# A change to a kernel

A Trainium2 kernel in raw Bass. Each change is traced through the code before it is run; then its result is given, and at the end why.

## The inputs

From the reference program:

~~~python
D_MODEL = 2048
BATCH = 1
SEQ = 128
DEPTH = 1
DEC_BATCH = 1
DEC_SEQ = 256
PAST_LEN = 128
GRID_W = 64
MIX_W = D_MODEL
ML_HEADS = 4
ML_W = MIX_W // 2
ML_DH = ML_W // ML_HEADS
SSM_W = MIX_W - ML_W
SSM_P = 64
SSM_HEADS = SSM_W // SSM_P
SSM_N = 128
SSM_G = 2
SSM_R = SSM_HEADS // SSM_G
CONV_K = 5
CONV_CH = SSM_W + 2 * SSM_G * SSM_N
D_FF = 256 * ((8 * D_MODEL // 3 + 255) // 256)
CHUNK = 128
N_MOD = 9
EPS = 1e-6
COL_SIZES = (ML_W, ML_W, ML_W, ML_W, 2 * ML_HEADS, 2 * ML_HEADS, SSM_W, CONV_CH, 2 * SSM_HEADS)
COL_SPLITS = tuple(sum(COL_SIZES[:i + 1]) for i in range(len(COL_SIZES) - 1))
IN_W = sum(COL_SIZES)
kernel_name = "hybrid_mlstm_ssd_diffusion_step"
_drawn_inputs = setup_inputs
def setup_inputs(seed: int = 0) -> dict:
    key = jax.random.key(seed)
    ks = jax.random.split(key, 26)
    nrm = lambda k, shape, s: jax.random.normal(k, shape, jnp.float32) * s
    dt0 = jnp.exp(jax.random.uniform(ks[13], (DEPTH, 2, SSM_HEADS), jnp.float32, np.log(1e-3), np.log(1e-1)))
    gate_bias = nrm(ks[12], (DEPTH, 2, 2, ML_HEADS), 0.1)
    gate_bias = gate_bias.at[:, 1].add(jnp.linspace(3.0, 6.0, ML_HEADS, dtype=jnp.float32))
    return {
        'x_prompt': nrm(ks[0], (BATCH, SEQ, D_MODEL), 1.0),
        'x_sample': nrm(ks[1], (DEC_BATCH, DEC_SEQ, D_MODEL), 1.0),
        'state_mlstm_C': nrm(ks[2], (DEC_BATCH, DEPTH, 2, ML_HEADS, ML_DH, ML_DH), 0.5),
        'state_mlstm_n': nrm(ks[3], (DEC_BATCH, DEPTH, 2, ML_HEADS, ML_DH), 0.5),
        'state_mlstm_m': nrm(ks[4], (DEC_BATCH, DEPTH, 2, ML_HEADS), 1.0),
        'state_ssm': nrm(ks[5], (DEC_BATCH, DEPTH, 2, SSM_HEADS, SSM_P, SSM_N), 0.5),
        'c': nrm(ks[6], (DEC_BATCH, D_MODEL), 1.0),
        'c_ctx': nrm(ks[7], (D_MODEL,), 1.0),
        'w_ada': nrm(ks[8], (DEPTH, D_MODEL, N_MOD * D_MODEL), D_MODEL ** -0.5),
        'b_ada': nrm(ks[9], (DEPTH, N_MOD * D_MODEL), 0.02),
        'norm_g': 1.0 + nrm(ks[10], (DEPTH, 6, D_MODEL), 0.05),
        'w_in': nrm(ks[11], (DEPTH, D_MODEL, IN_W), D_MODEL ** -0.5),
        'gate_bias': gate_bias,
        'dt_bias': dt0 + jnp.log(-jnp.expm1(-dt0)),
        'a_log': jnp.log(jax.random.uniform(ks[14], (DEPTH, 2, SSM_HEADS), jnp.float32, 1.0, 16.0)),
        'd_skip': 1.0 + nrm(ks[15], (DEPTH, SSM_HEADS), 0.1),
        'conv_w': nrm(ks[16], (DEPTH, CONV_K, CONV_CH), CONV_K ** -0.5),
        'conv_b': nrm(ks[17], (DEPTH, CONV_CH), 0.02),
        'ml_norm_g': 1.0 + nrm(ks[18], (DEPTH, ML_W), 0.05),
        'ssm_norm_g': 1.0 + nrm(ks[19], (DEPTH, SSM_W), 0.05),
        'w_out': nrm(ks[20], (DEPTH, MIX_W, D_MODEL), MIX_W ** -0.5),
        'ffn_w_gate': nrm(ks[21], (DEPTH, 2, D_MODEL, D_FF), D_MODEL ** -0.5),
        'ffn_w_up': nrm(ks[22], (DEPTH, 2, D_MODEL, D_FF), D_MODEL ** -0.5),
        'ffn_w_down': nrm(ks[23], (DEPTH, 2, D_FF, D_MODEL), D_FF ** -0.5),
    }
def setup_inputs(seed=0):
    import zlib
    import numpy as np
    out = dict(_drawn_inputs(seed))
    spreads = {}
    factors = {}
    for name, (base, spread) in spreads.items():
        noise = np.random.default_rng([zlib.crc32(name.encode()), seed]).standard_normal(out[name].shape)
        drawn = base * np.exp(spread * noise) if base else spread * noise
        out[name] = __import__('jax').numpy.asarray(drawn.astype(out[name].dtype))
    for name, factor in factors.items():
        out[name] = (out[name] * factor).astype(out[name].dtype)
    return out
~~~

## The kernel

This version passes the check below. Parts that the changes do not touch are left out, as marked.

~~~python
from contextlib import ExitStack
import concourse.bass as bass
from concourse import mybir
ALU = mybir.AluOpType
ACT = mybir.ActivationFunctionType
F32 = mybir.dt.float32
F32R = mybir.dt.float32r
P = 128
D = 2048
KT = D // P
TOK_P, TOK_S = 128, 256
TOK = TOK_P + TOK_S
# ... lines 13 to 26 left out
N_MOD = 9
# ... lines 28 to 35 left out
PK, PC = 4, 256
PW = PK * PC
NR, NS, AHEAD = 8, 4, 3
U = KT // PK
FFN_IT = D_FF // 512
DOWN = D // PC
ADA_T = N_MOD * KT
ADA_FIRST = KT
# ... lines 44 to 56 stand in the diff
    if part == "tail":
        return [("d", 0, q) for q in range(DOWN)]
# ... lines 59 to 70 stand in the diff
    START_PIECES, ffn_pieces(0, "first"), (FFN_IT - 1) * ffn_pieces(0, "loop"), ffn_pieces(0, "tail"),
    (U + (XBC_T // 2) * U) * [("w", 0, 0)], SSM_PIECES, (HEADS // 2) * PAIR * [("w", 0, 0)], (D // PC) * U * [("w", 0, 0)],
    ffn_pieces(1, "first"), (FFN_IT - 1) * ffn_pieces(1, "loop"), ffn_pieces(1, "tail"))]
FFN1, LOOP1, TAIL1, P_GATES, P_SSM, P_HEADS, P_OUT, FFN2, LOOP2, TAIL2, TOTAL = [
# ... lines 75 to 84 stand in the diff
        n += bool(test(p))
# ... lines 86 to 95 stand in the diff
MASKED = -1e30
STEPS = ((0, 0), (0, 1), (1, 0), (2, 1), (2, 0), (1, 1))
N_STATE = 4
FIRST_VISIT = (0, 2, 3)
ADA_START = [ADA_FIRST // 2 * (v % 2) + v // 2 for v in range(ADA_FIRST)]
# ... lines 101 to 119 left out
        kind, hh = rest[:2]
# ... lines 121 to 130 left out
def at(const, i, per):
    return const if i is None else i * per + const
def of_piece(table, p, i, per, each=1):
    if i is None:
        return each * table[p]
    step = table[p + per] - table[p]
    assert per == PAIR or table[p + 2 * per] - table[p + per] == step
    return at(each * table[p], i, each * step)
class Tally:
    def __init__(self, eng, sem):
        self.eng, self.sem, self.n, self.i, self.per = eng, sem, 0, None, 0
    def enter(self, i, per):
        self.start, self.i, self.per = self.n, i, per
# ... lines 144 to 146 left out
    def link(self, ins):
        ins.then_inc(self.sem, 1)
        self.n += 1
        self.eng.wait_ge(self.sem, at(self.n, self.i, self.per))
def hybrid_step(nc, A):
    with ExitStack() as ctx:
        def sb(name, shape, dt=F32):
            return ctx.enter_context(nc.sbuf_tensor(name, shape, dt))
        def sem(name):
            return ctx.enter_context(nc.semaphore(name))
        xT = sb("xT", [P, KT, TOK])
        xn_hi = sb("xn_hi", [P, KT, TOK], F32R)
        xn_lo = sb("xn_lo", [P, KT, TOK], F32R)
        y = sb("y", [P, KT, TOK])
        hid_hi = sb("hid_hi", [P, 4, TOK], F32R)
        hid_lo = sb("hid_lo", [P, 4, TOK], F32R)
        w_raw = sb("w_raw", [P, NR, PW])
        w_hi = sb("w_hi", [P, NS, PW], F32R)
        w_lo = sb("w_lo", [P, NS, PW], F32R)
        idn = sb("idn", [P, P])
        ones = sb("ones", [P, P])
        maskneg = sb("maskneg", [P, 2, P])
        vecT = sb("vecT", [P, 432])
# ... lines 170 to 175 stand in the diff
        gcol = sb("gcol", [P, 16])
        dsk = sb("dsk", [P, SSM_H])
        dbc = sb("dbc", [P, P])
        small = sb("small", [P, 32])
        stats = sb("stats", [P, NCH, 6])
        AM = sb("AM", [P, 43 * 256])
        AX = xT[:, :, :].rearrange("p k t -> p (k t)")
        psum = [ctx.enter_context(nc.psum_tensor(f"bank{b}", [P, 512], F32)) for b in range(8)]
        def am(kb, n):
            return AM[:, int(kb * 256):int(kb * 256) + n]
        def ax(kb, n):
            return AX[:, int(kb * 256):int(kb * 256) + n]
        sq = am(16, 2 * TOK).rearrange("p (s t) -> p s t", s=2)
        std = am(19, TOK)
        xt = am(20.5, 2 * TOK).rearrange("p (s t) -> p s t", s=2)
        hn = am(23.5, 2 * TOK).rearrange("p (s t) -> p s t", s=2)
        sg = am(27, 2 * TOK).rearrange("p (s t) -> p s t", s=2)
        hidf = am(30, 2 * TOK).rearrange("p (s t) -> p s t", s=2)
        sq_acc = hidf[:, 0, :]
# ... lines 195 to 202 stand in the diff
        r_u, r_e, r_lw, r_d, r_q, r_sp, r_cs, r_Q, r_E, r_W, r_T4, r_li, r_t = rows
        r_P = ax(22.5, TOK)
        cols = am(15.25, 4 * NCH * P).rearrange("p (q c r) -> p q c r", q=4, c=NCH)
        C_Q, C_E, C_W, C_T = range(4)
        xs_tok = am(0, NCH * SSM_W).rearrange("p (c n) -> p c n", c=NCH)
        bm_tok = am(12, NCH * SSM_G * SSM_N).rearrange("p (c n) -> p c n", c=NCH)
        bcT = am(21.25, 4 * TOK).rearrange("p (s t) -> p s t", s=4)
        cv = am(27.25, 2 * TOK).rearrange("p (s t) -> p s t", s=2)
        cvs = am(30.25, 2 * TOK).rearrange("p (s t) -> p s t", s=2)
        ST = am(33.5, 2 * SSM_W).rearrange("p (d n) -> p d n", d=2)
        seg = ax(0, 8 * P).rearrange("p (h t) -> p h t", h=8)
        xdt = ax(4, GRP_W)
        xte = ax(6, GRP_W)
        cbs = ax(8, P)
        stt_ = ax(8.5, GRP_W)
        s_out = ax(10.5, GRP_W)
        s_raw = ax(12.5, 2 * 8 * P).rearrange("p (d j n) -> p d j n", d=2, j=8)
# ... lines 220 to 231 left out
        hset = [head_set(am(0, HS_N)), head_set(ax(0, HS_N))]
        cst = [am(21.25 + 4.25 * s, 2 * 2 * VW).rearrange("p (d k n) -> p d k n", d=2, k=2) for s in range(2)]
        mrow = am(29.75, 2 * TOK).rearrange("p (d t) -> p d t", d=2)
        ex = am(32.75, P)
        sT = am(33.25, P)
        ti = am(33.75, VW)
        num = am(34.85, VW)
        wk = am(35.95, DH)
        hacc = am(37, NCH * DH).rearrange("p (c n) -> p c n", c=NCH)
        c_out = am(40, 2 * VW).rearrange("p (k n) -> p k n", k=2)
        sigo = [ax(15.2 + 3 * s, 2 * TOK).rearrange("p (k t) -> p k t", k=2) for s in range(2)]
# ... lines 243 to 249 stand in the diff
        vec_tr, vec_ready, c_ready = sem("vec_tr"), sem("vec_ready"), sem("c_ready")
        xt_tr, xT_ready = sem("xt_tr"), sem("xT_ready")
        sq_added_pool = sem("sq_added_pool")
        sq_ready, sq_added, ss_mm, std_ready, xt_done = sem("sq_ready"), sem("sq_added"), sem("ss_mm"), sem("std_ready"), sem("xt_done")
        hn_ready, xn_hi_ready, xn_lo_ready = sem("hn_ready"), sem("xn_hi_ready"), sem("xn_lo_ready")
        silu_ready, hid_ready = sem("silu_ready"), sem("hid_ready")
        hid_hi_ready, hid_lo_ready = sem("hid_hi_ready"), sem("hid_lo_ready")
        y_zeroed, y_done, u_ready = sem("y_zeroed"), sem("y_done"), sem("u_ready")
        x_updated, x_updated_dve = sem("x_updated"), sem("x_updated_dve")
        out_tr, out_ready_dve, out_ready_act, out_stored = sem("out_tr"), sem("out_ready_dve"), sem("out_ready_act"), sem("out_stored")
        x_spilled, x_back = sem("x_spilled"), sem("x_back")
        gw_ready, gate_read, dve_row, act_row, gates_done = sem("gw_ready"), sem("gate_read"), sem("dve_row"), sem("act_row"), sem("gates_done")
        cols_tr, cols_ready, dec_mm, dec_ready, m_stored = sem("cols_tr"), sem("cols_ready"), sem("dec_mm"), sem("dec_ready"), sem("m_stored")
        conv_done, conv_silu, conv_tr, tok_ready = sem("conv_done"), sem("conv_silu"), sem("conv_tr"), sem("tok_ready")
        sr_loaded, st_tr, st_ready = sem("sr_loaded"), sem("st_tr"), sem("st_ready")
        ss_bc, ss_cb, ss_seg, ss_exp, ss_x = sem("ss_bc"), sem("ss_cb"), sem("ss_seg"), sem("ss_exp"), sem("ss_x")
        ss_wd, ss_wp, ss_y, ss_int, ss_yacc = sem("ss_wd"), sem("ss_wp"), sem("ss_y"), sem("ss_int"), sem("ss_yacc")
        ss_tmp, ss_ypool, ss_stm, ss_state, s_stored = sem("ss_tmp"), sem("ss_ypool"), sem("ss_stm"), sem("ss_state"), sem("s_stored")
        yt_tr, yt_ready = sem("yt_tr"), sem("yt_ready")
        qkv_ready, og_ready, z_silu, z_done = sem("qkv_ready"), sem("og_ready"), sem("z_silu"), sem("z_done")
        kv_tr, kv_tok, row_ready, m_bc, v_ones = sem("kv_tr"), sem("kv_tok"), sem("row_ready"), sem("m_bc"), sem("v_ones")
        c_loaded = [sem(f"c_loaded{s}") for s in range(2)]
        m_seg, m_exp, m_qk, m_s, m_num, m_int = sem("m_seg"), sem("m_exp"), sem("m_qk"), sem("m_s"), sem("m_num"), sem("m_int")
        m_ti, m_h, m_wk, m_upd, m_c, m_cstored = sem("m_ti"), sem("m_h"), sem("m_wk"), sem("m_upd"), sem("m_c"), sem("m_cstored")
        h_var, h_std, h_norm, h_tr, mix_ready, ms_scaled = sem("h_var"), sem("h_std"), sem("h_norm"), sem("h_tr"), sem("mix_ready"), sem("ms_scaled")
        def wait_lo(eng, p, i=None, per=0):
            if pool_splits(p):
                eng.wait_ge(w_lo_pool, of_piece(N_POOL, p, i, per))
            else:
                eng.wait_ge(w_lo_dve, of_piece(N_DVE, p, i, per))
        def wait_pe(eng, p, i=None, per=0):
            eng.wait_ge(pe_piece, of_piece(N_PE, p, i, per))
        def wait_raw(eng, p, i=None, per=0):
            eng.wait_ge(raw_loaded[p % NR], at(16 * (p // NR + 1), i, 16 * per // NR))
# ... lines 284 to 297 left out
        for name, count in (("x0", KT), ("y1", KT), ("x1", KT), ("ssm", KT // 2), ("y2", KT), ("x2", KT), ("y3", KT)):
# ... lines 299 to 312 left out
        SQ_ORDER = list(SQ)
        SSM_STEPS = [(g, c, d, n) for g in range(SSM_G) for n, (c, d) in enumerate(STEPS)]
        def ssm_before(n):
            return (sum(1 for x in SSM_STEPS[:n] if x[1]), sum(1 for x in SSM_STEPS[:n] if x[3] < N_STATE))
        def step_of(n, i):
            base = ((FFN1, LOOP1), (FFN2, LOOP2))[n][i is not None]
            return 0 if i is None else FFN_PER[n], [
                (base + j, *piece) for j, piece in enumerate(ffn_pieces(n, "first" if i is None else "loop"))]
        def tail_of(n):
            return (TAIL1, TAIL2)[n]
        def ada_unit(k, i):
# ... lines 324 to 339 stand in the diff
                    dst = w_raw[:, p % NR, :].rearrange("p (k n) -> p k n", k=PK)
                    sp.dma_start(dst, src).then_inc(raw_loaded[p % NR], 16)
                def block_of(w, c0, q):
                    return w[:, PK * q:PK * q + PK, bass.ds(c0, PC)]
                def ffn_step(n, i):
                    per, pieces = step_of(n, i)
                    f0 = 0 if i is None else i * 512 + 512
                    u0 = ada_unit(0, i) if i is None else i * ADA_STEP + ada_unit(0, i)
                    for p, kind, s, q in pieces:
                        if kind == "a":
                            src = block_of(w_ada, (u0 + s) * PC, q)
                        elif kind == "d":
                            src = w_down[n][:, bass.ds(i * PK, PK), PC * q:PC * q + PC]
                        else:
                            src = block_of(w_gate[n] if kind == "g" else w_up[n], f0 + PC * s, q)
# ... lines 355 to 361 left out
                for v, unit in enumerate(ADA_START):
                    if v == 2:
                        sp.dma_start(x_tok[:, 0, :], A["x_prompt"][0]).then_inc(x_loaded, 16)
                        sp.dma_start(x_tok[:, 1:3, :], A["x_sample"][0].rearrange("(c p) n -> p c n", p=P)).then_inc(x_loaded, 16)
# ... lines 366 to 368 left out
                sp.wait_ge(gw_ready, 1)
# ... lines 370 to 384 left out
                for kk in range(KT // 4):
                    for c in range(NCH):
                        n = NCH * kk + c
                        sp.wait_ge(out_ready_act if n % 2 else out_ready_dve, n // 2 + 1)
                        dst = A["y_prompt"][0] if c == 0 else A["y_sample"][0, P * (c - 1):P * c]
                        sp.dma_start(dst[:, 512 * kk:512 * kk + 512], out_tok[:, c, 512 * kk:512 * kk + 512]).then_inc(out_stored, 16)
                sp.wait_ge(out_stored, 16 * NCH * (KT // 4))
                sp.wait_ge(s_stored, 16 * 2 * SSM_G)
                sp.wait_ge(m_cstored, 32 * 2 * HEADS)
                sp.wait_ge(m_stored, 32)
            @block.tensor
            def _(pe):
# ... lines 397 to 401 left out
                def unit_piece(p, q, b0, i=None, per=0, fresh=None):
                    wait_lo(pe, p, i, per)
                    if fresh is not None:
                        pe.wait_ge(xn_lo_ready, fresh + PK * (q + 1))
                    for f in range(2):
                        for k in range(PK):
# ... lines 408 to 438 stand in the diff
                    pe.wait_ge(sq_ready, base + k + 1)
                    if k == 0 and base:
                        pe.wait_ge(std_ready, SQ_ORDER.index(name))
                    pe.matmul(SUM_BANK[:, 0:TOK], ones[:, :], sq[:, (base + k) % 2, :], start=(k == 0),
                              stop=(k == count - 1)).then_inc(ss_mm, 1)
                def added_sum(name):
                    base, count = SQ[name]
                    pe.wait_ge(*SQ_USED[base + count - 1])
                    if base:
                        pe.wait_ge(std_ready, SQ_ORDER.index(name))
                    pe.matmul(SUM_BANK[:, 0:TOK], ones[:, :], sq_acc, start=True, stop=True).then_inc(ss_mm, 1)
                pe.wait_ge(const_ready, 1)
                def vectors(blocks):
                    for r in blocks:
                        n, col = VEC_ROWS[r]
                        last = pe.transpose(psum[4][:, col:col + n], vec_rows[0:n, r, :], idn[0:n, 0:n])
                    last.then_inc(vec_tr, 1)
                pe.wait_ge(cond_loaded, 32)
                vectors((4,))
# ... lines 458 to 467 stand in the diff
                            vectors((0, 1, 2, 3))
                        if first_tile(v, q, 4) == KT - 1:
                            added_sum("x0")
                        t = first_tile(v, q)
                        if t is None:
# ... lines 473 to 475 left out
                        if t >= 2:
                            pe.wait_ge(xT_ready, t - 1)
# ... lines 478 to 484 stand in the diff
                        wait_lo(pe, p, i, FFN_PER[n])
                        if j == 0:
# ... lines 487 to 489 left out
                        for f in range(2):
                            bank = (4 if j % 2 else 2) + f
                            for k in range(PK):
                                last = product(psum[bank][:, 0:TOK], slot(p), k * PC + f * P, hid_hi[:, k, :],
                                               hid_lo[:, k, :], k == 0, k == PK - 1)
                        last.then_inc(pe_piece, 1)
                    def step(i):
                        per, pieces = step_of(n, i)
                        first = i is None
# ... lines 499 to 504 stand in the diff
                            read = 4 * (FFN_IT * n + (0 if first else 1)) + 2 * s
                            if kind == "g" and q == 0 and read:
                                pe.wait_ge(silu_ready, at(read, i, 4))
                            if kind == "u" and q == 0 and (s or first) and read:
                                pe.wait_ge(hid_ready, at(read, i, 4))
                            if kind == "u" and q == 0 and not first:
# ... lines 511 to 513 left out
                            else:
                                fresh = KT * (3 if n else 0) if first and (kind, s) == ("g", 0) else None
                                unit_piece(p, q, 0 if kind == "g" else 2, i, per, fresh)
                            if pending is not None:
                                ada_columns(pending, i)
                                pending = None
                    step(None)
# ... lines 521 to 557 left out
                pe.matmul(psum[2][:, 0:P], ones[:, :], r_t[:, 0:P], start=True, stop=True).then_inc(dec_mm, 1)
                pe.wait_ge(sr_loaded, 32)
                for n in range(4):
# ... lines 561 to 563 left out
                    for j in range(4):
                        last = pe.transpose(psum[half][:, P * j:P * j + P], s_raw[:, d, 4 * half + j, :], idn[:, :])
# ... lines 566 to 568 left out
                for n, (g, c, d, step) in enumerate(SSM_STEPS):
# ... lines 570 to 577 left out
                    for h in range(8):
                        r = ROW_SS[d] + 8 * g + h
                        pe.matmul(psum[4 + h // 4][:, P * (h % 4):P * (h % 4) + P], idn[:, r:r + 1].broadcast_to((P, P)),
# ... lines 581 to 588 stand in the diff
                    pe.wait_ge(ss_x, n + 1)
                    if n:
                        pe.wait_ge(ss_yacc, n)
# ... lines 592 to 599 left out
                    if step < N_STATE:
# ... lines 601 to 603 left out
                                             start=True, stop=True)
                        else:
                            for j in range(4):
# ... lines 607 to 613 stand in the diff
                    if t >= 2:
                        pe.wait_ge(yt_ready, t - 1)
                    for c in range(NCH):
                        last = pe.transpose(psum[4 + t % 2][:, P * c:P * c + P], yacc[:, c, P * t:P * t + P], idn[:, :])
# ... lines 618 to 621 left out
                with pe.Fori(0, HEADS // 2) as i:
                    def kv_transposes(hh):
# ... lines 624 to 626 left out
                        for n, src in enumerate((kT, vT)):
# ... lines 628 to 678 left out
                    for j, (col, hh, q) in enumerate(PAIR_ORDER):
                        unit = j // U
                        if q == 0 and unit >= 2:
                            if unit < 8:
                                pe.wait_ge(qkv_ready, at(2 * (unit - 1), i, 12))
                            else:
                                pe.wait_ge(og_ready, at(2 * (unit - 7), i, 4))
# ... lines 686 to 712 left out
            def _(act):
# ... lines 714 to 717 left out
                def make_hi(p, i=None, per=0):
                    wait_raw(act, p, i, per)
                    if M_OF[p] >= NS:
                        wait_pe(act, p - NS if per == PAIR else MAIN[M_OF[p] - NS], i, per)
                    act.activation(w_hi[:, slot(p), :], w_raw[:, p % NR, :], ACT.Copy).then_inc(w_hi_ready, 1)
# ... lines 723 to 730 left out
                def hi_of(src, ready, first):
                    for k in range(KT):
                        act.wait_ge(ready, first + k + 1)
                        act.activation(xn_hi[:, k, :], src(k), ACT.Copy).then_inc(xn_hi_ready, 1)
                def ffn(n):
# ... lines 736 to 747 left out
                    def step(i):
# ... lines 749 to 767 left out
                for n, (rows, block_, src) in enumerate((
# ... lines 769 to 775 left out
                    act.dma_start(vec_rows[rows[0]:rows[1], block_, :], src).then_inc(vec_loaded, 16)
                act.wait_ge(vec_ready, 1)
                act.activation(cT[:, :, 0], vecT[:, V_CCTX:V_CCTX + KT], ACT.Silu).then_inc(c_ready, 1)
                act.activation(cT[:, :, 1], vecT[:, V_C:V_C + KT], ACT.Silu).then_inc(c_ready, 1)
# ... lines 780 to 872 left out
                with act.Fori(0, HEADS // 2) as i:
# ... lines 874 to 878 left out
                    def b(hh, n):
                        c, d = STEPS[n]
                        if c:
# ... lines 882 to 884 left out
                            act.activation(ti, psum[6][:, 0:VW], ACT.Copy, scale=cols[:, C_E, c, bass.ds(row, 1)]).then_inc(m_ti, 1)
# ... lines 886 to 949 left out
            def _(dve):
# ... lines 951 to 956 left out
                def make_lo(p, i=None, per=0):
                    dve.wait_ge(w_hi_ready, of_piece(N_HI, p, i, per))
# ... lines 959 to 993 left out
                def post_norm(stage, name):
# ... lines 995 to 998 left out
                    def add_odd(k):
                        dve.wait_ge(u_ready, KT * stage + k + 1)
                        dve.tensor_tensor(xT[:, k, :], xT[:, k, :], y[:, k, :], ALU.add).then_inc(x_updated_dve, 1)
                    for k in range(KT):
                        for grp, (t0, t1) in enumerate(GROUPS):
                            last = dve.scalar_tensor_tensor(out=y[:, k, t0:t1], in0=y[:, k, t0:t1], scalar=coefG[:, k, grp:grp + 1],
                                                            in1=ROOT_BANK[:, t0:t1], op0=ALU.mult, op1=ALU.mult)
# ... lines 1006 to 1009 left out
                def add_square(name, k):
                    base, count = SQ[name]
                    dve.wait_ge(sq_ready, base + k + 1)
                    if k == 0:
                        dve.tensor_copy(sq_acc, sq[:, (base + k) % 2, :]).then_inc(sq_added, 1)
# ... lines 1015 to 1052 stand in the diff
                    def add_down(p, j, it, i=None, per=0):
                        wait_pe(dve, p, i, per)
                        for f in range(2):
                            t = 2 * j + f
                            if it or i is not None:
# ... lines 1058 to 1060 left out
                            dve.tensor_tensor(y[:, t, :], y[:, t, :], psum[(4 if j % 2 else 2) + f][:, 0:TOK], ALU.add).then_inc(y_done, 1)
# ... lines 1062 to 1068 left out
                            dve.tensor_tensor(hidf[:, f, :], sg[:, f, :], psum[2 + f][:, 0:TOK], ALU.mult).then_inc(hid_ready, 1)
                    def step(i):
                        per, pieces = step_of(n, i)
# ... lines 1072 to 1080 stand in the diff
                                add_down(p, q, 0, i, per)
                            if kind == "u" and q == U - 1:
                                hidden(p, 0 if i is None else 1, s, i, per)
                            if pending is not None:
                                ada_store(pending, i)
                                pending = None
                    dve.wait_ge(y_zeroed, n + 1)
                    step(None)
                    with dve.Fori(0, FFN_IT - 1) as i:
                        step(i)
                    name = "y3" if n else "y1"
                    for j in range(DOWN):
# ... lines 1093 to 1096 left out
                        else:
                            add_square(name, 2 * j - 2)
# ... lines 1099 to 1104 stand in the diff
                def first_tiles(pair):
                    dve.wait_ge(ada_done, 2 * pair + 2)
                    norm_coefs(0, 2 * pair, 2)
                    for k in (2 * pair, 2 * pair + 1):
                        scaled(0, k)
# ... lines 1110 to 1123 stand in the diff
                            dve.tensor_copy(vecT[:, c0:c1], psum[4][:, c0:c1])
                        dve.tensor_copy(vecT[:, V_BADA:V_CCTX], psum[4][:, V_BADA:V_CCTX]).then_inc(vec_ready, 1)
                        dve.wait_ge(vec_ready, 2)
                    if v == PAIR_AT:
                        dve.wait_ge(xT_ready, KT)
# ... lines 1129 to 1134 stand in the diff
                dve.wait_ge(ada_done, UNIT_SSM)
                post_norm(0, "y1")
# ... lines 1137 to 1140 left out
                def gate_part(m):
                    if m == 0:
                        wait_pe(dve, P_GATES + U - 1)
                        dve.wait_ge(cols_loaded, 16 * N_COLS)
                        dve.wait_ge(x_spilled, 16)
                        dve.tensor_scalar(r_u, psum[0][:, 0:TOK], gcol[:, 0:1], gcol[:, 1:2], ALU.add, ALU.mult).then_inc(gate_read, 1)
                        dve.tensor_scalar(r_li, psum[1][:, 0:TOK], gcol[:, 2:3], None, ALU.add).then_inc(gate_read, 1)
                        dve.wait_ge(gate_read, 2)
                        dve.scalar_tensor_tensor(out=r_t, in0=r_u, scalar=-1.0, in1=r_u, op0=ALU.mult, op1=ALU.max).then_inc(dve_row, 1)
                    if m == 1:
                        dve.wait_ge(act_row, 1)
                        dve.tensor_scalar(r_d, r_e, 1.0, None, ALU.add).then_inc(dve_row, 1)
# ... lines 1153 to 1187 left out
                    if m == 4:
# ... lines 1189 to 1198 left out
                        dve.tensor_scalar(r_t[:, 0:P], idn[:, :], gcol[:, 12:13], None, ALU.mult).then_inc(gates_done, 1)
# ... lines 1200 to 1249 left out
                dve.tensor_copy(dbc[:, :], psum[2][:, 0:P]).then_inc(dec_ready, 1)
                for n in range(4):
                    d, half = divmod(n, 2)
                    dve.wait_ge(st_tr, n + 1)
                    dve.tensor_copy(ST[:, d, GRP_W * half:GRP_W * half + GRP_W], psum[half][:, :]).then_inc(st_ready, 1)
# ... lines 1255 to 1260 stand in the diff
                    return v.rearrange("p (h q) -> p h q", q=SSM_P)
                for n, (g, c, d, step) in enumerate(SSM_STEPS):
# ... lines 1263 to 1268 left out
                    for h in range(8):
                        last = dve.scalar_tensor_tensor(out=seg[:, h, :], in0=psum[4 + h // 4][:, P * (h % 4):P * (h % 4) + P],
                                                        scalar=cols[:, C_Q, c, r0 + h:r0 + h + 1], in1=maskneg[:, d, :],
                                                        op0=ALU.add, op1=ALU.add)
                    last.then_inc(ss_seg, 1)
                    if n:
                        ada_store(UNIT_SSM + n - 1)
# ... lines 1276 to 1282 stand in the diff
                        dve.wait_ge(ss_ypool, carried)
# ... lines 1284 to 1290 stand in the diff
                                          ALU.mult).then_inc(ss_tmp, 1)
                    if step < N_STATE:
                        if c:
                            link(dve.tensor_tensor(heads_of(stt_), heads_of(ST[:, d, mine]), by_head(dbc[:, r0:r0 + 8]), ALU.mult))
                            dve.wait_ge(ss_stm, states + 1)
                            dve.tensor_tensor(ST[:, d, mine], stt_, psum[6][:, :], ALU.add).then_inc(ss_state, 1)
                        else:
                            dve.wait_ge(ss_stm, states + 1)
                            stored = 2 * g + step
# ... lines 1300 to 1302 left out
                ada_store(ADA_T // 2 - 1)
                for p in range(P_SSM - AHEAD, P_SSM):
                    split(p)
                dve.wait_ge(ada_done, ADA_T // 2)
# ... lines 1307 to 1310 left out
                with dve.Fori(0, HEADS // 2) as i:
# ... lines 1312 to 1318 left out
                    def start(hh):
                        for d in range(2):
                            row = i * 2 + (ROW_ML[d] + hh)
                            dve.tensor_scalar(mrow[:, d, :], r_P, idn[:, bass.ds(row, 1)], None, ALU.mult).then_inc(row_ready, 1)
                    def a(hh, n):
# ... lines 1324 to 1329 left out
                        dve.scalar_tensor_tensor(out=ex, in0=psum[4 + d][:, P * c:P * c + P], scalar=cols[:, C_Q, c, bass.ds(row, 1)],
                                                 in1=maskneg[:, d, :], op0=ALU.add, op1=ALU.add).then_inc(m_seg, 1)
# ... lines 1332 to 1334 left out
                    def b(hh, n):
# ... lines 1336 to 1350 left out
                        else:
                            dve.scalar_tensor_tensor(out=hacc[:, c, :], in0=num[:, 0:DH], scalar=small[:, 1:2], in1=hacc[:, c, :],
                                                     op0=ALU.mult, op1=ALU.add).then_inc(m_h, 1)
# ... lines 1354 to 1438 left out
            def _(pool):
# ... lines 1440 to 1445 left out
                def make_lo(p, i=None, per=0):
                    pool.wait_ge(w_hi_ready, of_piece(N_HI, p, i, per))
                    pool.tensor_tensor(w_lo[:, slot(p), :], w_raw[:, p % NR, :], w_hi[:, slot(p), :].bitcast(F32),
                                       ALU.subtract).then_inc(w_lo_pool, 1)
                def lo_of(done, src, tiles=range(KT)):
                    for k in tiles:
                        pool.wait_ge(xn_hi_ready, done + k + 1)
                        pool.tensor_tensor(xn_lo[:, k, :], src(k), xn_hi[:, k, :].bitcast(F32), ALU.subtract).then_inc(xn_lo_ready, 1)
                def update(stage):
                    for k in range(0, KT, 2):
                        pool.wait_ge(u_ready, KT * stage + k + 1)
                        pool.tensor_tensor(xT[:, k, :], xT[:, k, :], y[:, k, :], ALU.add).then_inc(x_updated, 1)
                def ffn(n):
# ... lines 1459 to 1464 left out
                    def step(i):
                        per, pieces = step_of(n, i)
                        for p, kind, s, q in pieces:
                            if kind != "a":
                                split(p, i, per)
                            if kind == "u" and q == U - 1:
                                hid_lo_part(0 if i is None else 1, s, i)
                    step(None)
                    with pool.Fori(0, FFN_IT - 1) as i:
                        step(i)
# ... lines 1475 to 1482 left out
                        last = pool.tensor_copy(gw_pad[:, :, dst:dst + n], gw_small[:, :, src:src + n])
                    last.then_inc(gw_ready, 1)
# ... lines 1485 to 1491 stand in the diff
                link(pool.memset(gcol[0:32, 1:2], -1.0))
                link(pool.memset(gcol[64:96, 1:2], -1.0))
# ... lines 1494 to 1500 left out
                for k in range(KT):
# ... lines 1502 to 1504 left out
                    else:
                        pool.wait_ge(sq_added_pool, k)
                        pool.tensor_tensor(sq_acc, sq_acc, sq[:, k % 2, :], ALU.add).then_inc(sq_added_pool, 1)
# ... lines 1508 to 1527 left out
                for n, (g, c, d, step) in enumerate(SSM_STEPS):
# ... lines 1529 to 1545 left out
                    if c:
                        pool.wait_ge(ss_tmp, carried + 1)
                        pool.wait_ge(ss_yacc, n + 1)
                        pool.tensor_tensor(yacc[:, c, mine], yacc[:, c, mine], ytmp, ALU.add).then_inc(ss_ypool, 1)
# ... lines 1550 to 1600 left out
~~~

## The check

Each version is built for the chip and then run in the instruction-level simulator with its race detector on. The run must end, and the outputs must be finite and agree with the reference within bounds. A version can fail by a data race, a semaphore race, a deadlock, NaN or inf, wrong values, a read of memory that it has not written, or a refusal by the build. The simulator fills memory that was never written with NaN and refuses most reads of bytes that still belong to an earlier tile.

## Change 1, to the kernel above

~~~diff
--- before.py
+++ after.py
@@ -44,13 +44,12 @@
 ADA_STEP = 4
 ADA_SSM = ADA_T // 2 - ADA_FIRST - ADA_STEP * FFN_IT
 PAIR_AT = 9
-def spread(main, ada, m0, m1):
-    out, done = [], 0
-    for m, piece in enumerate(main):
-        upto = min(max(m + 1 - m0, 0), m1 - m0) * len(ada) // (m1 - m0)
-        out += ada[done:upto] + [piece]
-        done = upto
-    return out
+SPREAD_END = "amamamm"
+def spread(main, ada, part):
+    body = 2 * "aam" + 6 * "am" + 2 * SPREAD_END if part == "first" else "mmmam" + 5 * SPREAD_END
+    main, ada = list(main), list(ada)
+    assert body.count("m") == len(main) and body.count("a") == len(ada)
+    return [(ada if kind == "a" else main).pop(0) for kind in body]
 def ada_units(n):
     return [("a", k, q) for k in range(n) for q in range(U)]
 def ffn_pieces(n, part):
@@ -59,12 +58,10 @@
     main = [(kind, s, q) for kind, s in (("g", 0), ("d", 0), ("u", 0), ("g", 1), ("u", 1)) if kind != "d" or part == "loop"
             for q in range(DOWN if kind == "d" else U)]
     if n == 0:
-        return spread(main, ada_units(ADA_STEP), len(main) - ADA_STEP * U, len(main))
+        return spread(main, ada_units(ADA_STEP), part)
     return main
-def start_on_dve(v, q):
-    return q >= (U // 2 if v < PAIR_AT else U - 1)
-SSM_PIECES = [("p" if q < U - 1 else "a", n, q) for n in range(ADA_SSM) for q in range(U)]
-START_PIECES = [("a" if start_on_dve(v, q) else "p", v, q) for v in range(ADA_FIRST) for q in range(U)]
+SSM_PIECES = ada_units(ADA_SSM)
+START_PIECES = ada_units(ADA_FIRST)
 PAIR = 2 * 5 * U
 FFN_PER = [len(ffn_pieces(n, "loop")) for n in range(2)]
 _PHASES = [[k for k, _, _ in part] for part in (
@@ -75,10 +72,10 @@
     sum(len(x) for x in _PHASES[:n + 1]) for n in range(len(_PHASES))]
 P_XBC = P_GATES + U
 KINDS = [k for part in _PHASES for k in part]
-MAIN = [p for p, k in enumerate(KINDS) if k not in "ap"]
+MAIN = [p for p, k in enumerate(KINDS) if k != "a"]
 M_OF = {p: m for m, p in enumerate(MAIN)}
 def pool_splits(p):
-    return p < P_GATES or M_OF[p] % 4 == 3
+    return M_OF[p] < AHEAD or M_OF[p] % 4 == 3
 def counts(test):
     out, n = [], 0
     for p in range(TOTAL):
@@ -86,10 +83,9 @@
         out.append(n)
     return out
 N_HI = counts(lambda p: p in M_OF)
-N_PE = counts(lambda p: KINDS[p] != "a")
+N_PE = counts(lambda p: True)
 N_DVE = counts(lambda p: p in M_OF and not pool_splits(p))
 N_POOL = counts(lambda p: p in M_OF and pool_splits(p))
-N_ADA = counts(lambda p: KINDS[p] == "a")
 ROW_ML = (0, 64)
 ROW_SS = (32, 96)
 SCAN = ((0, 64), (64, 128))
@@ -170,6 +166,7 @@
         modT = sb("modT", [P, ADA_T, 2])
         cT = sb("cT", [P, KT, 2])
         ada_row = sb("ada_row", [P, PC])
+        sel = sb("sel", [P, 2])
         coefA = sb("coefA", [P, KT, 2])
         coefG = sb("coefG", [P, KT, 2])
         eps = sb("eps", [P, 1])
@@ -195,8 +192,6 @@
         x_tok = y[:, :, :].rearrange("p k t -> p (k t)").rearrange("p (c n) -> p c n", c=NCH)
         vec_rows = am(20.5, 5 * P).rearrange("p (s n) -> p s n", s=5)
         out_tok = am(0, NCH * D).rearrange("p (c n) -> p c n", c=NCH)
-        ada_acc = am(33, 4 * PC).rearrange("p (e g n) -> p e g n", e=2, g=2)
-        ada_acc_ssm = ax(16.5, 4 * PC).rearrange("p (e g n) -> p e g n", e=2, g=2)
         gw_small = am(37, KT * 48).rearrange("p (k n) -> p k n", k=KT)
         gw_pad = am(0, KT * PC).rearrange("p (k n) -> p k n", k=KT)
         rows = [ax(1.5 * r, TOK) for r in range(13)]
@@ -243,7 +238,7 @@
         x_wait = nc.dram_tensor("x_wait", (P, KT * TOK), F32).ap()
         raw_loaded = [sem(f"raw_loaded{s}") for s in range(NR)]
         w_hi_ready, w_lo_dve, w_lo_pool, pe_piece = sem("w_hi_ready"), sem("w_lo_dve"), sem("w_lo_pool"), sem("pe_piece")
-        ada_sum, ada_acc_ready, ada_row_ready = sem("ada_sum"), sem("ada_acc_ready"), sem("ada_row_ready")
+        ada_clear, ada_row_ready = sem("ada_clear"), sem("ada_row_ready")
         ada_cols, ada_done = sem("ada_cols"), sem("ada_done")
         const_ready, pool_step, dve_step = sem("const_ready"), sem("pool_step"), sem("dve_step")
         x_loaded, cond_loaded, vec_loaded, cols_loaded, gw_loaded = sem("x_loaded"), sem("cond_loaded"), sem("vec_loaded"), sem("cols_loaded"), sem("gw_loaded")
@@ -324,16 +319,14 @@
             return ADA_FIRST + k + (0 if i is None else ADA_STEP)
         UNIT_SSM = ADA_T // 2 - ADA_SSM
         SUM_BANK, ROOT_BANK = psum[0], psum[5]
-        def ada_places(unit):
-            return (ada_acc_ssm, psum[0], psum[1]) if unit >= UNIT_SSM else (ada_acc, psum[6], psum[7])
+        def ada_bank(unit):
+            return psum[(0 if unit >= UNIT_SSM else 6) + unit % 2]
         with nc.Block() as block:
             @block.sync
             def _(sp):
                 def load(p, src, i=None, per=0):
                     old = p - NR
                     if old >= 0 and KINDS[old] == "a":
-                        sp.wait_ge(ada_sum, of_piece(N_ADA, old, i, per, 2 * PK))
-                    elif old >= 0 and KINDS[old] == "p":
                         wait_pe(sp, old, i, per)
                     elif old >= 0:
                         wait_lo(sp, old, i, per)
@@ -408,31 +401,24 @@
                             last = product(psum[b0 + f][:, 0:TOK], slot(p), k * PC + f * P, xn_hi[:, PK * q + k, :],
                                            xn_lo[:, PK * q + k, :], q == 0 and k == 0, q == U - 1 and k == PK - 1)
                     last.then_inc(pe_piece, 1)
-                def ada_piece(p, q, unit):
-                    acc, rows, columns = ada_places(unit)
-                    wait_raw(pe, p)
-                    if q == 0 and unit and unit != UNIT_SSM:
-                        pe.wait_ge(ada_row_ready, rows_before(unit))
+                def ada_piece(p, q, unit, i=None, per=0):
+                    wait_raw(pe, p, i, per)
+                    if q == 0:
+                        if unit in (0, 1):
+                            pe.wait_ge(ada_clear, 1)
+                        elif unit in (UNIT_SSM, UNIT_SSM + 1):
+                            pe.wait_ge(ada_clear, 2)
+                        if unit >= 2:
+                            pe.wait_ge(ada_done, at(unit - 1, i, ADA_STEP))
                     for k in range(PK):
-                        last = pe.matmul(rows[0:2, 0:PC], cT[:, PK * q + k, :], w_raw[:, p % NR, k * PC:k * PC + PC],
-                                         start=(q == 0 and k == 0), stop=(KINDS[p + 1] == "a" and k == PK - 1))
+                        last = pe.matmul(ada_bank(unit)[32 * k:32 * k + 2, 0:PC], cT[:, PK * q + k, :],
+                                         w_raw[:, p % NR, k * PC:k * PC + PC], start=(q == 0), stop=(q == U - 1))
                     last.then_inc(pe_piece, 1)
-                def rows_before(unit):
-                    return unit if unit <= ADA_FIRST else ADA_FIRST + unit - UNIT_SSM
-                def ada_columns(unit, i=None, shared=False):
-                    acc, rows, columns = ada_places(unit)
-                    pe.wait_ge(ada_acc_ready, at(unit + 1, i, ADA_STEP))
-                    if shared:
-                        pe.wait_ge(ada_row_ready, rows_before(unit) + 1)
-                    if unit:
-                        pe.wait_ge(ada_done, at(unit, i, ADA_STEP))
+                def ada_columns(unit, i=None):
+                    pe.wait_ge(ada_row_ready, at(unit + 1, i, ADA_STEP))
                     for f in range(2):
-                        if shared:
-                            pe.matmul(columns[:, 2 * f:2 * f + 2], ada_row[:, P * f:P * f + P], idn[:, 0:2], start=(f == 0), stop=False,
-                                      skip_group_check=True)
-                        for g in range(2):
-                            last = pe.matmul(columns[:, 2 * f + g:2 * f + g + 1], acc[:, 0, g, P * f:P * f + P], ones[:, 0:1],
-                                             start=(not shared and f == 0 and g == 0), stop=True, skip_group_check=True)
+                        last = pe.matmul(ada_bank(unit)[:, PC + 2 * f:PC + 2 * f + 2], ada_row[:, P * f:P * f + P], sel[:, :],
+                                         start=True, stop=True)
                     last.then_inc(ada_cols, 1)
                 def square_sum(name, k):
                     base, count = SQ[name]
@@ -458,10 +444,9 @@
                 pe.wait_ge(c_ready, 2)
                 for v in range(ADA_FIRST):
                     for q in range(U):
-                        if not start_on_dve(v, q):
-                            ada_piece(U * v + q, q, v)
-                        if v and not start_on_dve(v, q) and start_on_dve(v, q + 1):
-                            ada_columns(v - 1, shared=True)
+                        ada_piece(U * v + q, q, v)
+                        if v and q == 1:
+                            ada_columns(v - 1)
                         if v == 0 and q == U - 1:
                             pe.wait_ge(vec_loaded, 16 * N_VEC)
                             pe.wait_ge(vec_ready, 1)
@@ -478,7 +463,7 @@
                         for c in range(NCH):
                             last = pe.transpose(psum[2 + t % 2][:, P * c:P * c + P], x_tok[:, c, P * t:P * t + P], idn[:, :])
                         last.then_inc(xt_tr, 1)
-                ada_columns(ADA_FIRST - 1, shared=True)
+                ada_columns(ADA_FIRST - 1)
                 def ffn(n):
                     tiles_before = KT * (FFN_IT * n) + (KT if n else 0)
                     def down_piece(p, j, it, i=None):
@@ -499,6 +484,7 @@
                         pending = None
                         for p, kind, s, q in pieces:
                             if kind == "a":
+                                ada_piece(p, q, ada_unit(s, i), i, per)
                                 if q == U - 1:
                                     pending = ada_unit(s, i)
                                 continue
@@ -581,8 +567,8 @@
                                   r_P[:, tok], start=True, stop=True)
                     pe.matmul(psum[6][:, 0:P], bcT[:, g, tok], bcT[:, 2 + g, tok], start=True, stop=True).then_inc(ss_bc, 1)
                     if n:
-                        ada_columns(UNIT_SSM + n - 1, shared=True)
-                    for q in range(U - 1):
+                        ada_columns(UNIT_SSM + n - 1)
+                    for q in range(U):
                         ada_piece(P_SSM + U * n + q, q, UNIT_SSM + n)
                     pe.wait_ge(ss_wd, n + 1)
                     pe.wait_ge(ss_wp, n + 1)
@@ -607,7 +593,7 @@
                                 last = pe.matmul(psum[6][:, P * j:P * j + P], xte[:, P * j:P * j + P],
                                                  bm_tok[:, 0, SSM_N * g:SSM_N * g + SSM_N], start=True, stop=True)
                         last.then_inc(ss_stm, 1)
-                ada_columns(ADA_T // 2 - 1, shared=True)
+                ada_columns(ADA_T // 2 - 1)
                 pe.wait_ge(ss_yacc, len(SSM_STEPS))
                 pe.wait_ge(ss_ypool, ssm_before(len(SSM_STEPS))[0])
                 for t in range(KT // 2):
@@ -1015,38 +1001,17 @@
                     else:
                         dve.wait_ge(*SQ_USED[base + k - 1])
                         dve.tensor_tensor(sq_acc, sq_acc, sq[:, (base + k) % 2, :], ALU.add).then_inc(sq_added, 1)
-                def ada_piece(p, q, unit, i=None, per=0):
-                    sums = ada_places(unit)[0]
-                    wait_raw(dve, p, i, per)
-                    first = not (q and KINDS[unit_piece_before(p)] == "a")
-                    if first and unit:
+                def ada_rows_out(p, unit, i=None, per=0):
+                    wait_pe(dve, p, i, per)
+                    if unit:
                         dve.wait_ge(ada_cols, at(unit, i, ADA_STEP))
-                    steps = 2 * PK * (N_ADA[p] - 1)
-                    per_steps = 0 if i is None else 2 * PK * (N_ADA[p + per] - N_ADA[p])
-                    for k in range(PK):
-                        for g in range(2):
-                            w, c = w_raw[:, p % NR, PC * k:PC * k + PC], cT[:, PK * q + k, g:g + 1]
-                            acc = sums[:, k % 2, g, :]
-                            if first and k < 2:
-                                step = dve.tensor_scalar(acc, w, c, None, ALU.mult)
-                            else:
-                                dve.wait_ge(ada_sum, at(steps - 3, i, per_steps))
-                                step = dve.scalar_tensor_tensor(out=acc, in0=w, scalar=c, in1=acc, op0=ALU.mult, op1=ALU.add)
-                            step.then_inc(ada_sum, 1)
-                            steps += 1
-                    if q == U - 1:
-                        dve.wait_ge(ada_sum, at(steps, i, per_steps))
-                        dve.tensor_tensor(sums[:, 0, :, :], sums[:, 0, :, :], sums[:, 1, :, :], ALU.add).then_inc(ada_acc_ready, 1)
-                def unit_piece_before(p):
-                    return next(x for x in range(p - 1, -1, -1) if KINDS[x] in "ap")
-                def ada_rows_out(unit):
-                    dve.tensor_copy(ada_row[0:2, :], ada_places(unit)[1][0:2, 0:PC]).then_inc(ada_row_ready, 1)
+                    dve.tensor_copy(ada_row[:, :], ada_bank(unit)[:, 0:PC]).then_inc(ada_row_ready, 1)
                 def ada_store(unit, i=None, t0=None):
                     dve.wait_ge(ada_cols, at(unit + 1, i, ADA_STEP))
                     if t0 is None:
                         t0 = 2 * unit if i is None else i * (2 * ADA_STEP) + 2 * unit
                     bias = vecT[:, bass.ds(t0 + V_BADA, 2)].unsqueeze(2).broadcast_to((P, 2, 2))
-                    dve.tensor_tensor(modT[:, bass.ds(t0, 2), :], ada_places(unit)[2][:, 0:4].rearrange("p (f g) -> p f g", f=2),
+                    dve.tensor_tensor(modT[:, bass.ds(t0, 2), :], ada_bank(unit)[:, PC:PC + 4].rearrange("p (f g) -> p f g", f=2),
                                       bias, ALU.add).then_inc(ada_done, 1)
                 def ffn(n):
                     tiles_before = KT * (FFN_IT * n) + (KT if n else 0)
@@ -1072,9 +1037,9 @@
                         pending = None
                         for p, kind, s, q in pieces:
                             if kind == "a":
-                                ada_piece(p, q, ada_unit(s, i), i, per)
                                 if q == U - 1:
                                     pending = ada_unit(s, i)
+                                    ada_rows_out(p, pending, i, per)
                                 continue
                             split(p, i, per)
                             if kind == "d":
@@ -1099,6 +1064,9 @@
                             add_square(name, 2 * j - 1)
                     add_square(name, KT - 2)
                     add_square(name, KT - 1)
+                for bank in range(2):
+                    last = dve.memset(psum[6 + bank][:, :], 0.0)
+                last.then_inc(ada_clear, 1)
                 dve.wait_ge(vec_tr, 1)
                 dve.tensor_copy(vecT[:, V_CCTX:V_CCTX + 32], psum[4][:, V_CCTX:V_CCTX + 32]).then_inc(vec_ready, 1)
                 dve.wait_ge(c_ready, 2)
@@ -1110,14 +1078,8 @@
                     for k in (2 * pair, 2 * pair + 1):
                         modulated(0, k)
                 for v in range(ADA_FIRST):
-                    for q in range(U):
-                        if start_on_dve(v, q):
-                            ada_piece(U * v + q, q, v)
-                        elif start_on_dve(v, q + 1):
-                            if v:
-                                ada_store(v - 1, t0=2 * ADA_START[v - 1])
-                            wait_pe(dve, U * v + q)
-                            ada_rows_out(v)
+                    if v:
+                        ada_store(v - 1, t0=2 * ADA_START[v - 1])
                     if v == 0:
                         dve.wait_ge(vec_tr, 2)
                         for c0, c1 in ((0, 124), (128, 188)):
@@ -1129,6 +1091,7 @@
                         inverse_root("x0")
                     if v >= PAIR_AT:
                         first_tiles(v - PAIR_AT)
+                    ada_rows_out(U * v + U - 1, v)
                 ada_store(ADA_FIRST - 1, t0=2 * ADA_START[-1])
                 first_tiles(KT // 2 - 1)
                 ffn(0)
@@ -1255,6 +1218,9 @@
                 dve.wait_ge(cols_ready, 4)
                 dve.wait_ge(dec_ready, 1)
                 dve.wait_ge(st_ready, 4)
+                for bank in range(2):
+                    last = dve.memset(psum[bank][:, :], 0.0)
+                last.then_inc(ada_clear, 1)
                 def by_head(v, n=8):
                     return v.unsqueeze(2).broadcast_to((P, n, SSM_P))
                 def heads_of(v):
@@ -1276,7 +1242,6 @@
                     dve.wait_ge(ss_exp, n + 1)
                     dve.wait_ge(ss_cb, n + 1)
                     dve.tensor_tensor(seg[:, 0:4, :], seg[:, 0:4, :], cbs.unsqueeze(1).broadcast_to((P, 4, P)), ALU.mult).then_inc(ss_wd, 1)
-                    ada_piece(P_SSM + U * n + U - 1, U - 1, UNIT_SSM + n)
                     dve.wait_ge(ss_y, n + 1)
                     dve.wait_ge(ss_x, n + 1)
                     if carried:
@@ -1284,7 +1249,7 @@
                     if n:
                         dve.wait_ge(ss_yacc, n)
                     dve.tensor_tensor(yacc[:, c, mine], yacc[:, c, mine], psum[7][:, :], ALU.add).then_inc(ss_yacc, 1)
-                    ada_rows_out(UNIT_SSM + n)
+                    ada_rows_out(P_SSM + U * n + U - 1, UNIT_SSM + n)
                     if c:
                         dve.wait_ge(ss_int, carried + 1)
                         dve.tensor_tensor(heads_of(ytmp), heads_of(psum[6][:, :]), by_head(cols[:, C_E, c, r0:r0 + 8]),
@@ -1485,7 +1450,9 @@
                 link(pool.memset(idn[:, :], 0.0))
                 link(pool.affine_select(out=idn[:, :], in_=idn[:, :], compare_op=ALU.not_equal, fill=1.0, base=0,
                                         pattern=[[-1, P]], channel_multiplier=1))
-                link(pool.memset(ada_row[:, :], 0.0))
+                link(pool.tensor_tensor(sel[:, :], idn[:, 0:2], idn[:, 32:34], ALU.add))
+                link(pool.tensor_tensor(sel[:, :], sel[:, :], idn[:, 64:66], ALU.add))
+                link(pool.tensor_tensor(sel[:, :], sel[:, :], idn[:, 96:98], ALU.add))
                 link(pool.memset(ones[:, :], 1.0))
                 link(pool.memset(gcol[:, :], 0.0))
                 link(pool.memset(gcol[:, 1:2], 1.0))
~~~

### Trace

1. The hunks in order.
 - `spread` becomes a fixed pattern; `SSM_PIECES` and `START_PIECES` become all kind "a".
 - `MAIN`, `pool_splits`, `N_PE` are redefined; `N_ADA` goes.
 - `sel` [P,2] is added; `ada_acc` and `ada_acc_ssm` go.
 - `ada_sum` and `ada_acc_ready` go; `ada_clear` comes.
 - `ada_bank(unit)` picks bank 6/7, or 0/1 from `UNIT_SSM`, by parity.
 - SP frees "a" slots by `wait_pe`.
 - PE: `ada_piece` writes four quadrants; `ada_columns` multiplies `ada_row` by `sel`, and is called at new places.
 - DVE: products go; `ada_rows_out` copies 128 partitions; two memset pairs come; start calls move.
 - Pool: the memset of `ada_row` goes; three adds build `sel`.

2. Counts. U = 4, D_FF = 5632, FFN_IT = 11, ADA_T = 144, ADA_SSM = 72-16-44 = 12, UNIT_SSM = 60. First body: m = 2+6+8 = 16 and a = 4+6+6 = 16, against 16 main pieces and 16 ada pieces. Loop body: m = 4+20 = 24, a = 1+15 = 16, against 16+8 and 16. The assert holds. The loop has 40 pieces, a multiple of NR; its 24 mains are a multiple of NS and of 4, so slots and `pool_splits` repeat.

3. Do static look-backs repeat across trips? `load` uses `KINDS[p - NR]`, and `make_hi` uses `MAIN[M_OF[p] - NS]`. On trip 0 these fall in the first body, later in the loop body. Both end in two copies of "amamamm" (14 pieces, 8 mains), covering 8 pieces and 4 mains back. Looking ahead three mains from the loop's end meets "mmm", and the eight adjacent "d" pieces of the tail begin the same way. `N_PE` steps by 40, which matches an increment for every piece now that `ada_piece` always ends in `last.then_inc(pe_piece, 1)`.

4. Numerical layout. Piece q, tile k writes `[32 * k:32 * k + 2, 0:PC]` with `start=(q == 0)`. Is clearing by one k harmful to another? The Trainium skill's PSUM page says first_mm clears per bank and per 32-partition quadrant; the four k lie in four quadrants, so no. Start partitions 0, 32, 64, 96 are the column tiles that the skill's TensorE page allows. `sel` has ones at rows 32k+g of column g, so `ada_row.T @ sel` sums the four partial rows. Output columns PC+2f+g match the store's `"p (f g) -> p f g"`. The second f's start clears only bits, so the first f's data stays.

5. Unwritten partitions. The copy reads all 128, while matmuls write eight. DVE memsets banks 6 and 7 whole before anything, and `ada_clear` 1 gates units 0 and 1. Column matmuls touch columns 256 to 259 only. Partitions 2 to 31 of each quadrant stay zero in columns 0 to 255: an inactive partition's data is untouched, per the same page. For banks 0 and 1, the second memset follows `dve.wait_ge(st_ready, 4)`, so the transposes are finished and read; `ada_clear` 2 gates units 60 and 61. Both memsets share one increment on the last, and the VectorE queue is strict FIFO with a drain between operations. Zero times `sel` never meets NaN.

6. Bank reuse. Can PE write a bank while DVE reads it? Unit u at q = 0 waits `ada_done` u-1, that is, units 0 to u-2 stored. Unit 5 uses bank 7; unit 3's store is finished, and DVE may be reading unit 4 in bank 6. `ada_columns(u)` waits `ada_row_ready` u+1, after the copy. In the loop, unit 20 waits 19+4i, and parity is fixed because ADA_STEP is 4. `ada_row` is rewritten only after `ada_cols` reaches u, so the column matmul has read it. No unordered pair remains.

7. Raw slots. PE reads after `wait_raw`; SP reloads after `wait_pe(sp, old, i, per)`. For p = 8 that is N_PE[0] = 1. The count is enough, as matmuls complete in program order.

8. Does the start phase deadlock? At v, PE does q0, q1, then `ada_columns(v - 1)`, needing `rows_out(v-1)`, which ends DVE's trip v-1. DVE's trip v starts with store(v-1), needing those columns. v = 1: rows_out(0) after piece 3; PE pieces 4 and 5; columns(0); store(0). v = 0: PE transposes the vectors at q = 3 after its piece, so DVE's wait on `vec_tr` 2 is met. v = 2: q0 waits `ada_done` 1, given in DVE's trip 1.

9. Trip 9 is delicate. `rows_out(9)` now follows `xT_ready` KT and `inverse_root("x0")`. If PE issued `added_sum("x0")` after q = 1 of v = 10, columns(9) would block it. `first_tile` is left out, so its last place is not visible. If the sum is at v = 9, or at v = 10 with q = 0, nothing blocks: those need only store(8), which DVE does first in trip 9. With PAIR_AT = 9 an end at or before v = 9 is the natural reading, but this stays the open risk.

10. Pre-split pieces move: first mains were at 65, 67, 69 and are now 66, 69, 71. Loading 71 needs PE past 63. Piece 63 follows columns(14), which needs rows_out(14), after first_tiles(5). The old 69 needed piece 61, which already waited for rows of unit 14. The place of the pre-split by ACT is left out, and nothing printed shows a cycle.

11. FFN trips. DVE at the last "a" waits for that PE piece, then calls `split` at the next main, then stores after `ada_cols`. PE does the next main, whose low half was split three mains earlier, then the columns. At split(m), `make_hi` for m+3 needs PE past m-1. Span of raw slots from m to m+3: at most 7 in the first body, below NR = 8. DVE now makes three of four low parts here, as the unchanged `split(p, i, per)` already does for the second FFN; `M_OF[p] < AHEAD` leaves the first three with Pool.

12. SSM trip n. PE: columns(59+n), four pieces of unit 60+n, then `ss_wd`. DVE stores 59+n early and copies rows after `ss_yacc`. n = 2: q0 waits `ada_done` 61, unit 60, stored in DVE's trip 1. n = 11: the final columns follow rows_out(71), then store(71). No circle. The printed SSM matmuls use banks 4 to 7.

13. `sel` is written by linked Pool operations on SBUF after `idn`; PE waits `const_ready`. `ada_row` is fully written before its first read, so the lost memset is not missed. SBUF growth is small. No printed line still uses `N_ADA`, `ada_sum` or `start_on_dve`.

14. Weighing: no printed line leads to a failure. The riskiest new access is the 128-partition PSUM copy, closed by the memsets with `ada_clear`. The remaining doubt is the order around trip 9, a possible deadlock resting on unseen lines. Forecast: the version should pass.

Verdict before the run: it passes the check (chance of passing: 83 in 100).

### Result

The version passed the check. It also gave the right result on a Trainium2 chip.

## Why change 1 passed

A near version failed with a data race:

~~~text
RaceCondition: Single-core race (core 0)
WRITE(w_raw) without proper synchronization with prior op READ(w_raw) which is PE instruction #1337, but this WRITE is only synchronized with PE instructions through #1336. The current op is SDMA packets on HWDGE queue of SP (qSPDynamicHW) engines 0,1,2,3,4,5,6,7,8,9,10,11,12,13,14,15 (#139 on engine 0).
Prior Instruction I-2844 :  PE Matmult wait:S[raw_loaded1]>=R[PE_tmp_2841] out=[dt.float32@bank7_set:[[512, 2], [1, 256]]] in=[dt.float32@w_raw_set+1024:[[8192, 128], [1, 256]], dt.float32@cT_set+8:[[32, 128], [1, 2]]] start_tensor_calc=False stop_tensor_calc=False tile_size=(128, 32) tile_position=(0, 0) 
[cut]
~~~

From that version to this one:

~~~diff
--- before.py
+++ after.py
@@ -45,11 +45,10 @@
 ADA_SSM = ADA_T // 2 - ADA_FIRST - ADA_STEP * FFN_IT
 PAIR_AT = 9
-def spread(main, ada):
-    out, done = [], 0
-    for m, piece in enumerate(main):
-        upto = (m + 1) * len(ada) // len(main)
-        out += ada[done:upto] + [piece]
-        done = upto
-    return out
+SPREAD_END = "amamamm"
+def spread(main, ada, part):
+    body = 2 * "aam" + 6 * "am" + 2 * SPREAD_END if part == "first" else "mmmam" + 5 * SPREAD_END
+    main, ada = list(main), list(ada)
+    assert body.count("m") == len(main) and body.count("a") == len(ada)
+    return [(ada if kind == "a" else main).pop(0) for kind in body]
 def ada_units(n):
     return [("a", k, q) for k in range(n) for q in range(U)]
@@ -60,5 +59,5 @@
             for q in range(DOWN if kind == "d" else U)]
     if n == 0:
-        return spread(main, ada_units(ADA_STEP))
+        return spread(main, ada_units(ADA_STEP), part)
     return main
 SSM_PIECES = ada_units(ADA_SSM)
@@ -1217,10 +1216,10 @@
                     dve.wait_ge(st_tr, n + 1)
                     dve.tensor_copy(ST[:, d, GRP_W * half:GRP_W * half + GRP_W], psum[half][:, :]).then_inc(st_ready, 1)
+                dve.wait_ge(cols_ready, 4)
+                dve.wait_ge(dec_ready, 1)
+                dve.wait_ge(st_ready, 4)
                 for bank in range(2):
                     last = dve.memset(psum[bank][:, :], 0.0)
                 last.then_inc(ada_clear, 1)
-                dve.wait_ge(cols_ready, 4)
-                dve.wait_ge(dec_ready, 1)
-                dve.wait_ge(st_ready, 4)
                 def by_head(v, n=8):
                     return v.unsqueeze(2).broadcast_to((P, n, SSM_P))
~~~

The easiest place to break is the slot release in the rolled FFN loop. `load` picks its wait while the program is built, from `KINDS[old]` with `old = p - NR`. For the loop's first eight pieces, that entry lies in the first body; on later trips the same slots were last filled by the loop body's tail.

The near version's even `spread` gives "am" 16 times, then "mamam" 8 times. The last eight kinds are "amamamam" and "mammamam". At the second place the table says main, so SP uses `wait_lo`, while on later trips the slot holds an "a" piece that only PE reads.

The message fits that place: the loop starts at 64 + 32 = 96, so its second piece uses slot 1, as in `raw_loaded1` and `w_raw_set+1024`. The old piece, index 33, is the loop's 14th ada piece: unit offset 3, q = 1. Hence bank 7, `cT_set+8` and `start_tensor_calc=False`. The message names no trip.

Here both bodies end with `2 * SPREAD_END` or more, 14 equal pieces, so eight back is the same kind on every trip and `wait_pe` stands where PE reads. The rule that such a write must be ordered after the read comes from the message; the static choice comes from the code.

The trace in hindsight. Step 3 decided it: it asked whether the static look-backs repeat and closed them with the two equal endings, which is the difference from the near version that bears on the message. The diff also moves the memsets of banks 0 and 1 below the waits, the place that step 5 used; the message, about `w_raw`, says nothing of that order. Recounted: 16 mains and 16 ada pieces in the first body, 24 and 16 in the loop, 40 pieces per trip, 8 mains in the last 14 pieces.

Steps 9 and 10 rested on left-out lines, the place of `added_sum("x0")` and of ACT's pre-split; the run ended, so neither place deadlocks in the version as built. Step 11 likewise leaned on the unseen body of `split`. The chip run gave the right result, reported separately from the simulator pass.

To carry over. When a change reorders pieces around a rolled loop whose waits are chosen at build time by looking back a fixed number of pieces, compare the kinds at the end of the peeled first part with those at the end of the loop body, over at least the look-back distance.
